# A change to a kernel

A Trainium2 kernel in raw Bass. Each change is traced through the code before it is run; then its result is given, and at the end why.

## The inputs

From the reference program:

~~~python
D_MODEL = 1024
BATCH = 1
SEQ = 1024
DEPTH = 2
DEC_BATCH = 8
DEC_SEQ = 1
PAST_LEN = 4096
PAGE_SIZE = 128
N_EVEN = (DEPTH + 1) // 2
N_ODD = DEPTH // 2
A_HEADS = 4
A_DK = 128
A_DV = 128
A_QK = A_HEADS * A_DK
A_WIDTH = A_HEADS * A_DV
A_CONV_CH = 2 * A_QK + A_WIDTH
CONV_W = 4
DELTA_CHUNK = 64
B_HEADS = 8
B_KV = 2
B_HPG = B_HEADS // B_KV
B_DH = 64
B_WIDTH = B_HEADS * B_DH
N_BRANCH = 3
B_KV_COLS = N_BRANCH * 2 * B_KV * B_DH
CMP_BLK = 32
SEL_BLK = 64
SEL_TOPK = 16
WINDOW = 512
SEL_QBLK = 64
WIN_QBLK = 128
B_SCALE = B_DH ** -0.5
EVEN_SIZES = (A_CONV_CH, A_HEADS, A_HEADS, A_WIDTH, B_WIDTH, B_KV_COLS, B_HEADS * N_BRANCH)
EVEN_IN = A_CONV_CH + 2 * A_HEADS + A_WIDTH + B_WIDTH + B_KV_COLS + B_HEADS * N_BRANCH
C_HEADS = 4
C_DK = 128
C_DV = 256
C_QK = C_HEADS * C_DK
C_WIDTH = C_HEADS * C_DV
C_LOWRANK = 16
GLA_TAU = 16.0
GLA_CHUNK = 16
ODD_SIZES = (C_QK, C_QK, C_WIDTH, C_LOWRANK, C_WIDTH)
ODD_IN = 2 * C_QK + 2 * C_WIDTH + C_LOWRANK
NEG = -1e30
~~~

The reference program's inputs, by name, type and shape:

~~~text
x_prompt: float32 [1, 1024, 1024]
x_sample: float32 [8, 1, 1024]
cache_nsa_kv: float32 [320, 1, 128, 4, 2, 64]
state_nsa_win: float32 [1, 8, 512, 2, 2, 64]
state_delta_conv: float32 [1, 8, 3, 1536]
state_delta_S: float32 [1, 8, 4, 128, 128]
state_gla_S: float32 [1, 8, 4, 128, 256]
page_table: int32 [8, 32]
w_in_even: float32 [1, 1024, 3360]
conv_w_delta: float32 [1, 4, 1536]
delta_A_log: float32 [1, 4]
delta_dt_bias: float32 [1, 4]
delta_norm_g: float32 [1, 128]
w_out_even: float32 [1, 1024, 1024]
w_in_odd: float32 [1, 1024, 3088]
w_gla_gate2: float32 [1, 16, 512]
b_gla_gate2: float32 [1, 512]
gla_norm_g: float32 [1, 256]
w_out_odd: float32 [1, 1024, 1024]
w_ffn_gate: float32 [2, 1024, 2816]
w_ffn_up: float32 [2, 1024, 2816]
w_ffn_down: float32 [2, 2816, 1024]
ln_g: float32 [2, 2, 1024]
ln_b: float32 [2, 2, 1024]
~~~

## The kernel

This version passes the check below. Parts that the changes do not touch are left out, as marked.

~~~python
import math
from contextlib import ExitStack, contextmanager
import numpy as np
import concourse.bass as bass
from concourse import mybir
from concourse.alu_op_type import AluOpType as ALU
ACT = mybir.ActivationFunctionType
F32 = mybir.dt.float32
I32 = mybir.dt.int32
F32R = mybir.dt.float32r
AX = mybir.AxisListType
P = 128
D = 1024
KD = D // P
T = 1024
TT = T // P
NS = 8
N = T + NS
# ... lines 19 to 25 left out
GV = 256
PAGES = 32
PGRP = 4
NG = PAGES // PGRP
Q_A, K_A, V_A, GATE_A, Q_B, K_CMP, V_CMP, K_SEL, V_SEL, K_WIN, V_WIN, SMALL = 0, 4, 8, 12, 16, 20, 21, 22, 23, 24, 25, 26
# ... lines 31 to 78 left out
def twin(nc, name, shape, part=None):
    offset = -(-nc.sbuf_base // 32) * 32
    rounded = list(shape)
    if part:
        offset += part[0] * N * 4
        rounded[1] = part[1] - part[0]
    with nc.sbuf_tensor(name, shape, F32) as tile:
        yield tile, nc.alloc_sbuf_tensor_at(name + "_rounded", rounded, F32R, offset=offset)
class Ring:
    def __init__(self, nc, stack, name, kn, load):
        self.nc, self.name, self.load = nc, name, load
        self.raw, self.lo = stack.enter_context(twin(nc, name + "_w", [P, 2, kn, P]))
        self.hi = stack.enter_context(nc.sbuf_tensor(name + "_w_hi", [P, 2, kn, P], F32R))
# ... lines 92 to 178 left out
def split_weights(pool, r, w_in, w_split, raw, hi, lo, steps, per, first=0):
# ... lines 180 to 188 left out
def project_even_phase(nc, r, name, chunks, load, out, small, ring):
    total = chunks[-1][1]
    flat = out[:].rearrange("p k n -> p (k n)")
    with phase(nc) as ctx:
        raw, hi, lo = ring.raw, ring.hi, ring.lo
# ... lines 194 to 303 left out
        self.ln, self.rows, self.low = ln, rows, low
# ... lines 305 to 309 left out
def chain_phase(nc, r, layer, tag, lay, load_out, reload, odd=None):
    KH = KF // 2
# ... lines 312 to 317 left out
    def at(name, shape, dt, block):
# ... lines 319 to 321 left out
    with phase(nc) as ctx:
        raw, lo = ctx.enter_context(twin(nc, tag + "_w", [P, 3 * KH, P]))
        hi = ctx.enter_context(nc.sbuf_tensor(tag + "_w_hi", [P, 3 * KH, P], F32R))
# ... lines 325 to 689 left out
        def _(act):
# ... lines 691 to 764 left out
            else:
                act.preload_act_table_set("natural_log_exp_and_others")
                for n, (_, rows) in enumerate(tiles):
# ... lines 768 to 773 left out
                    act.activation(row_stat[0:rows, n, 2:3], row_stat[0:rows, n, 1:2], ACT.Ln, bias=r.bias[0:rows, 0:1],
                                   scale=1 / D).then_inc(row_logged, 1)
                    act.wait_ge(row_logged, n + 1)
                    act.activation(row_stat[0:rows, n, 2:3], row_stat[0:rows, n, 2:3], ACT.Exp,
                                   scale=-0.5).then_inc(row_rstd, 1)
        @block.vector
        def _(v):
# ... lines 781 to 788 left out
            def fold(nm, c):
                sums = sums_a if nm is na else sums_b
                sq = nm.rows[:, :, cols(c)]
# ... lines 792 to 802 left out
            def scale(nm, c):
# ... lines 804 to 987 left out
def rows_gates_phase(nc, r):
    S = r.H[:, SMALL, :]
# ... lines 990 to 992 left out
    with phase(nc) as ctx:
        def sb(name, shape):
            return ctx.enter_context(nc.sbuf_tensor("rg_" + name, shape, F32))
        rows_, tail = sb("rows", [P, TT, 512]), sb("conv_tail", [11, 12 * P])
# ... lines 997 to 1018 left out
        def _(sp):
            def keys(s):
# ... lines 1021 to 1060 left out
        def _(pe):
# ... lines 1062 to 1078 left out
            def score(s):
                pe.wait_ge(q_spread, 1)
                pe.wait_ge(kt_kept, s + 1)
                mm = pe.matmul(r.ps[0:R, 6, :], Qs[:, s, :], KT[:, s % 2, :], start=(s == 0), stop=(s == NS - 1))
                mm.then_inc(win_scored, 1)
# ... lines 1084 to 1102 left out
        def _(act):
            def rows(n):
                _, count, cols, dst, _ = units[n]
                act.wait_ge(rows_turned, 2 * n + 1)
                act.copy(dst[0:count, :], r.ps[0:count, n % 2 * 2, :]).then_inc(rows_kept, 1)
            act.preload_act_table_set("natural_log_exp_and_others")
            act.wait_ge(tables_set, 1)
            act.activation(z[B, :], S[B, :], ACT.Exp, scale=-1.0).then_inc(beta_exped, 1)
            act.activation(z[C, :], S[C, :], ACT.Exp, scale=-1.0).then_inc(nsa_exped, 1)
# ... lines 1112 to 1116 left out
            act.activation(az[G, :], az[G, :], ACT.Exp, scale=-1.0).then_inc(abs_exped, 1)
            act.wait_ge(abs_exped, 1)
            act.activation(az[G, :], az[G, :], ACT.Ln, bias=1.0).then_inc(abs_logged, 1)
            for s in range(NS):
                act.wait_ge(k_turned, s + 1)
                if s >= 2:
                    act.wait_ge(win_scored, s - 1)
                act.copy(KT[:, s % 2, :], r.ps[:, 4 + s % 2, :]).then_inc(kt_kept, 1)
# ... lines 1125 to 1128 left out
            act.copy(r.tok[0:NS, 8, :], r.ps[0:NS, 2, 3 * NSMALL:4 * NSMALL]).then_inc(tok_kept, 1)
        @block.vector
        def _(v):
# ... lines 1132 to 1147 left out
            v.tensor_scalar(z[G, :], S[G, :], par[G, 0:1], None, ALU.add).then_inc(z_ready, 1)
# ... lines 1149 to 1160 left out
            v.reciprocal(S[Z, :], z[Z, :]).then_inc(gates_ready, 1)
# ... lines 1162 to 1172 left out
            v.tensor_copy(S[G, T:N], z[G, T:N]).then_inc(g_summed, 1)
            for n in range(7, 11):
                rows(n)
            v.wait_ge(win_scored, NS)
# ... lines 1177 to 1179 left out
def even_core_phase(nc, r):
    flat = r.H[:].rearrange("p k n -> p (k n)")
    ORDER = tuple(range(TT))
    UNITS = [(t, g) for t in ORDER for g in range(2)]
    NU = len(UNITS)
# ... lines 1185 to 1196 left out
    for t, g in UNITS[:NU]:
        first.append(first[-1] + len(sel_groups(t)) + len(win_groups(t)))
    GT = first[-1]
    with phase(nc) as ctx:
        def sb(name, shape, dt=F32):
            return ctx.enter_context(nc.sbuf_tensor("ec_" + name, shape, dt))
        at = [0]
        def room(*shape):
            n = math.prod(shape)
            at[0] += n
            assert at[0] <= KD * N
            out = r.X[:].rearrange("p k n -> p (k n)")[:, at[0] - n:at[0]]
            return out if len(shape) == 1 else out.rearrange("p (a n) -> p a n", a=shape[0])
        Psel, Pwin = (r.H[:, K_CMP:K_CMP + 2, :].rearrange("p k n -> p (k n)")[:, s:e] for s, e in
                      ((0, 1024), (1024, 1664)))
# ... lines 1212 to 1218 stand in the diff
        PTw = [room(6, P), r.H[:, V_WIN, 0:6 * P].rearrange("p (b n) -> p b n", b=6)]
        ntop, den, coef = sb("ntop", [P, 2, 3]), sb("den", [P, 2, 3]), sb("coef", [P, 2, 3])
        KP = [room(PGRP, 384) for _ in range(2)]
        KT = room(2, 512)
        tables = room((SMALL_LEVELS + 1) * 32 + (LEVELS - SMALL_LEVELS) * P)
        n32, nfull = SMALL_LEVELS * 32, (LEVELS - SMALL_LEVELS) * P
        level32 = tables[:, 0:n32].rearrange("p (l n) -> p l n", n=32)
# ... lines 1226 to 1243 stand in the diff
         o_kept, cmp_weighed) = [nc.alloc_semaphore("ec_" + s) for s in
                    ("tables_in", "means_ready", "vcb_turned", "vcb_kept", "q_ready", "sel_scored", "win_scored",
                     "sel_masked", "win_masked", "sel_top", "win_top", "sel_exped", "win_exped", "sel_coef",
                     "win_coef", "sel_scaled", "win_scaled", "turned", "kept", "o_ready", "o_kept",
# ... lines 1248 to 1260 left out
            nc.alloc_semaphore("es_" + s) for s in
            ("q_zero", "q_spread", "k_turned", "kt_kept", "pooled", "mean_kept", "sc_ready", "sc_kept", "sc_stored")]
# ... lines 1263 to 1268 stand in the diff
        s_sel = r.ps[:, 0:2, :].rearrange("p b n -> p (b n)")
        s_win = r.ps[:, 2:4, :].rearrange("p b n -> p (b n)")
        O = s_win[:, 672:672 + P]
# ... lines 1272 to 1279 left out
            return r.ps[:, b, :].rearrange("p (h n) -> p h n", h=4)
        def p_bank(lv):
# ... lines 1282 to 1287 stand in the diff
        @block.sync
        def _(sp):
# ... lines 1290 to 1294 left out
            def load_pages(n):
# ... lines 1296 to 1298 left out
                for j in range(PGRP):
                    at_ = s * PAGES + c * PGRP + j
                    page = sp.value_load(r.pages[0:1, at_:at_ + 1], min_val=0, max_val=n_pool - 1)
                    sp.dma_start(KP[s % 2][:, j, :],
                                 cache[bass.ds(page, 1), :, 0:384].squeeze(0)).then_inc(kp_in[s % 2], 16)
                    sp.dma_start(r.v_packed[s, :, c * PGRP + j, :],
                                 cache[bass.ds(page, 1), :, 384:512].squeeze(0)).then_inc(v_packed[s % 2], 16)
# ... lines 1306 to 1331 left out
            sp.dma_start(r.o_dS_p[0, 0].rearrange("h d e -> d h e"), S[:]).then_inc(stored, 16)
# ... lines 1333 to 1339 left out
        def _(pool):
# ... lines 1341 to 1352 left out
            with pool.Fori(0, TT) as c:
# ... lines 1354 to 1356 left out
                pool.tensor_copy(VT[:], r.H[:, V_A:V_A + 4, cols]).then_inc(v_copied, 1)
# ... lines 1358 to 1360 left out
                pool.tensor_tensor(KTd[:], r.H[:, K_A:K_A + 4, cols], RN[:, 4:8, :], ALU.mult).then_inc(qk_ready, 1)
                pool.wait_ge(decay_ready, c + 1)
                pool.tensor_tensor(DL[:], DL[:], upper4, ALU.mult).then_inc(dl_masked, 1)
                pool.wait_ge(dl_masked, c + 1)
                pool.tensor_tensor(DLB[:], DL[:], BB[:], ALU.mult).then_inc(dlb_ready, 1)
                pool.wait_ge(qk_ready, c + 1)
                pool.tensor_tensor(QG[:], QT[:], EG[:], ALU.mult).then_inc(qg_ready, 1)
# ... lines 1368 to 1370 left out
                pool.tensor_tensor(DT32, ident32, AM32[:, 0], ALU.subtract).then_inc(dt_updated, 1)
# ... lines 1372 to 1381 left out
                pool.wait_ge(tables_in, 128)
                gate = r.H[:, GATE_A:GATE_A + 4, cols]
# ... lines 1384 to 1411 stand in the diff
                    return
                pe.wait_ge(sel_scaled, i * NU + (j + 1))
                pe.wait_ge(kept, i * GT + (first[j] + n + 1))
                for q, b in enumerate(sel_groups(t)[n]):
                    mm = pe.transpose(r.ps[:, 4, q * P:(q + 1) * P], Psel[:, b * P:(b + 1) * P], r.ident[:])
                mm.then_inc(turned, 1)
            def turn_win(i, j, n):
# ... lines 1419 to 1421 left out
                lo = max(0, t - 4)
                pe.wait_ge(win_scaled, i * NU + (j + 1))
                pe.wait_ge(kept, i * GT + (first[j] + len(sel_groups(t)) + n + 1))
                for q, b in enumerate(win_groups(t)[n]):
                    src = Pcmp[:] if b is None else Pwin[:, (b - lo) * P:(b - lo + 1) * P]
# ... lines 1427 to 1473 left out
            def each32(b, lhs, rhs):
                pe.sem_inc(ordered, 1)
                for h in H4:
                    for g in range(4):
                        at_ = slice(32 * g, 32 * g + 32)
                        mm = pe.matmul(bank32(b)[at_, h, :], lhs[at_, h, :], rhs[at_, h, :], start=True, stop=True)
                return mm
            def delta(c, k):
                if k == 0:
# ... lines 1483 to 1485 left out
                    pe.matmul(r.ps[:, 7, :], r.ones[:], SQ[:, 4:8, :], start=True, stop=True).then_inc(sums_ready, 1)
# ... lines 1487 to 1503 left out
                elif k == 3:
# ... lines 1505 to 1507 left out
                    each(7, KTd, QT).then_inc(kk_ready, 1)
# ... lines 1509 to 1539 left out
                elif k == 18:
# ... lines 1541 to 1547 left out
                    for h in H4:
                        pe.matmul(bank(6)[:, h, :], S[:, h, :], QG[:, h, :], start=(h == 0), stop=False,
                                  skip_group_check=True)
                elif k == 19:
                    pe.wait_ge(vn_ready, c + 1)
                    for h in H4:
                        mm = pe.matmul(bank(6)[:, h, :], VN[:, h, :], QK[:, h, :], start=False, stop=True,
                                       skip_group_check=True)
                    mm.then_inc(od_ready, 1)
                    each(7, KE, VN).then_inc(ds_ready, 1)
                elif k == 20:
                    pe.wait_ge(o_squared, c + 1)
                    pe.wait_ge(s_ready, c + 2)
                    pe.matmul(r.ps[:, 7, :], r.ones[:], OS, start=True, stop=True).then_inc(o_summed, 1)
            pe.wait_ge(means_ready, 2)
            pe.transpose(r.ps[0:32, 6, 0:P], vcbT[:], r.ident[:]).then_inc(vcb_turned, 1)
            pe.wait_ge(vcb_kept, 1)
            pe.wait_ge(q_spread, 1)
            pe.wait_ge(tables_in, 128)
            pe.sem_inc(turned, 1)
# ... lines 1568 to 1574 stand in the diff
                    for u in range(HALF):
                        j = half * HALF + u
                        if u % 2 == 0:
# ... lines 1578 to 1599 left out
        def _(act):
            act.preload_act_table_set("natural_log_exp_and_others")
            def exp_sel(i, j):
# ... lines 1603 to 1606 left out
                act.wait_ge(sel_top, i * NU + (j + 1))
                act.activation(Psel[:, 0:hi], s_sel[:, 0:hi], ACT.Exp, bias=ntop[:, s, 1:2],
                               accum_out=den[:, s, 1:2]).then_inc(sel_exped, 1)
            def exp_win(i, j):
# ... lines 1611 to 1613 left out
                act.wait_ge(win_top, i * NU + (j + 1))
# ... lines 1615 to 1618 left out
            def keep(i, j, n):
# ... lines 1620 to 1622 left out
                dst, at_ = (PTs[g], 4 * n) if n < n_sel else (PTw[g], 4 * (n - n_sel))
# ... lines 1624 to 1634 left out
            def pages_kept(c, s):
                act.wait_ge(k_turned, c * NS + (s + 1))
                act.copy(KT[:, s % 2, :], r.ps[:, 5, :]).then_inc(kt_kept, 1)
            def begin(c):
                act.wait_ge(ws_ready, c + 1)
                act.wait_ge(tables_in, 128)
                act.activation(SQ[:], r.H[:, Q_A:Q_A + 8, bass.ds(c * P, P)], ACT.Square).then_inc(squared, 1)
# ... lines 1642 to 1651 left out
            def delta(c, k):
                if k == 0:
                    act.wait_ge(sums_ready, c + 1)
                    act.activation(RN[:, 0:4, :], bank(6), ACT.Ln, bias=eps128[:, 0:1])
                    act.activation(RN[:, 4:8, :], bank(7), ACT.Ln, bias=r.bias[:, 1:2]).then_inc(logged, 1)
                    act.wait_ge(logged, c + 1)
                    act.activation(RN[:], RN[:], ACT.Exp, scale=-0.5).then_inc(rn_ready, 1)
                elif k == 1:
                    act.wait_ge(decay_in, c + 1)
                    act.activation(DL[:], DL[:], ACT.Exp)
                    act.activation(EG[:], GB[:], ACT.Exp)
                    act.activation(e4[:], tk[:, 4:12], ACT.Exp).then_inc(decay_ready, 1)
                elif 5 <= k <= 16 and k % 2:
                    lv = (k - 3) // 2
                    act.wait_ge(p_ready, c * LEVELS + (lv + 1))
                    if lv < SMALL_LEVELS:
                        act.copy(PS32, bank32(p_bank(lv))).then_inc(p_kept, 1)
                    else:
                        act.copy(PS[:], bank(p_bank(lv))).then_inc(p_kept, 1)
                elif k == 17:
                    act.wait_ge(uw_ready, c + 2)
                    act.activation(WT, bank(6), ACT.Copy, scale=-1.0).then_inc(wt_kept, 1)
                elif k == 19:
                    act.wait_ge(od_ready, c + 1)
                    act.activation(OS, bank(6), ACT.Square).then_inc(o_squared, 1)
                elif k == 20:
                    act.wait_ge(o_summed, c + 1)
# ... lines 1679 to 1684 stand in the diff
            act.wait_ge(tables_in, 128)
            exp_sel(0, 0)
            with act.Fori(0, TT // 2) as i:
                for half in range(2):
                    c = i * 2 + half
                    for u in range(HALF):
                        j = half * HALF + u
                        if u == 0:
                            begin(c)
                        if u % 2 == 0:
# ... lines 1695 to 1700 stand in the diff
                        if u == 1:
                            values_scaled(c)
                        if u % 2:
# ... lines 1704 to 1710 left out
                            delta(c, step(3 * u + 2))
                        pages_kept(c, u)
                        if u == 0:
# ... lines 1714 to 1719 stand in the diff
            v.memset(Pcmp[:], 0.0)
            v.tensor_reduce(kcb[:], r.H[:, K_CMP, 0:T].rearrange("p (c j) -> p c j", j=32), AX.X, ALU.add)
# ... lines 1722 to 1730 stand in the diff
                    mm = v.tensor_copy(Q32[64 * g:64 * g + 64, :, h + 4 * g], r.H[64 * g:64 * g + 64, Q_B + h, T:N])
            mm.then_inc(q_spread, 1)
            v.wait_ge(vcb_turned, 1)
# ... lines 1734 to 1739 left out
            v.sem_inc(win_scored, 1)
            v.sem_inc(sc_stored, 16)
            for u in range(2):
# ... lines 1743 to 1760 stand in the diff
                v.wait_ge(sel_scored, i * NU + (j + 1))
                v.tensor_tensor(s_sel[:, hi - P:hi], s_sel[:, hi - P:hi], causal[:], ALU.add).then_inc(sel_masked, 1)
                v.wait_ge(sel_masked, i * NU + (j + 1))
                v.tensor_reduce(ntop[:, s, 1:2], s_sel[:, 0:hi], AX.X, ALU.max, negate=True).then_inc(sel_top, 1)
            def max_win(i, j):
                t, g = UNITS[j]
                lo, hi = spans(t)
                s, w = j % 2, hi - lo
                v.wait_ge(win_scored, i * NU + (j + 2))
                v.tensor_tensor(s_win[:, w - P:w], s_win[:, w - P:w], causal[:], ALU.add)
                if t >= 4:
                    v.tensor_tensor(s_win[:, 0:P], s_win[:, 0:P], oldest[:], ALU.add)
                v.tensor_tensor(s_win[:, 640:672], s_win[:, 640:672], cmp_add[:, t, :], ALU.add).then_inc(win_masked, 1)
                v.wait_ge(win_masked, i * NU + (j + 1))
                v.tensor_reduce(ntop[:, s, 0:1], s_win[:, 640:672], AX.X, ALU.max, negate=True)
                v.tensor_reduce(ntop[:, s, 2:3], s_win[:, 0:w], AX.X, ALU.max, negate=True).then_inc(win_top, 1)
            def weigh_sel(i, j):
                t, g = UNITS[j]
                s, hi, pos = j % 2, spans(t)[1], j // 2
                v.wait_ge(sel_exped, i * NU + (j + 2))
                v.reciprocal(coef[:, s, 1:2], den[:, s, 1:2]).then_inc(sel_coef, 1)
                v.wait_ge(sel_coef, i * NU + (j + 1))
                v.tensor_scalar(Psel[:, 0:hi], Psel[:, 0:hi], coef[:, s, 1:2], gates[:, pos % 2, g, 1:2], ALU.mult,
                                ALU.mult).then_inc(sel_scaled, 1)
            def weigh_win(i, j):
                t, g = UNITS[j]
                s, w, pos = j % 2, spans(t)[1] - spans(t)[0], j // 2
                v.wait_ge(win_exped, i * NU + (j + 2))
                v.reciprocal(coef[:, s, 0:3:2], den[:, s, 0:3:2]).then_inc(win_coef, 1)
                v.wait_ge(win_coef, i * NU + (j + 1))
# ... lines 1791 to 1799 left out
            def evict(i, j):
                t, g = UNITS[j]
                v.wait_ge(o_ready, i * TT + (j // 2 + 2))
                v.tensor_scalar(flat[:, bass.ds(i * N + (Q_B * N + t * P), P)], O, 1.0, None, ALU.mult).then_inc(o_kept, 1)
# ... lines 1804 to 1811 left out
            def begin(c):
                v.tensor_copy(tk[:, 0:4], r.tok[:, bass.ds(c, 1), R_BETA:R_BETA + 4].squeeze(1))
                v.tensor_copy(tk[:, 4:8], r.tok[:, bass.ds(c, 1), R_G:R_G + 4].squeeze(1)).then_inc(tk_ready, 1)
            def delta(c, k):
                if k == 1:
# ... lines 1817 to 1819 left out
                    v.tensor_copy(BB[:], bank(7)).then_inc(gb_kept, 1)
# ... lines 1821 to 1823 left out
                    v.tensor_tensor(tk[:, 8:12], GB[:, :, P - 1], tk[:, 4:8], ALU.subtract).then_inc(decay_in, 1)
# ... lines 1825 to 1832 left out
                elif k == 3:
                    v.wait_ge(dlb_ready, c + 1)
                    v.wait_ge(kk_ready, c + 1)
                    for g in range(4):
                        at_ = slice(32 * g, 32 * g + 32)
                        mm = v.tensor_tensor(A32[at_], own(bank(6), g), own(DLB, g), ALU.mult)
                    mm.then_inc(a32_ready, 1)
                    v.tensor_tensor(AT[:], bank(6), DLB[:], ALU.mult).then_inc(at_ready, 1)
                    v.tensor_tensor(QK[:], bank(7), DL[:], ALU.mult).then_inc(qk_kept, 1)
                elif k == 4:
                    v.wait_ge(qg_ready, c + 1)
                    v.wait_ge(p_ready, c * LEVELS + 1)
                    v.tensor_tensor(D32, ident32, bank32(6), ALU.subtract).then_inc(d_updated, 1)
                elif 6 <= k <= 16 and k % 2 == 0:
# ... lines 1847 to 1849 left out
                    if lv < LEVELS - 1:
# ... lines 1851 to 1853 left out
                        elif lv == SMALL_LEVELS - 1:
                            for g in range(4):
                                at_ = slice(32 * g, 32 * g + 32)
# ... lines 1857 to 1861 left out
                    if lv < SMALL_LEVELS - 1:
                        mm = v.tensor_tensor(DT32, DT32, bank32(p_bank(lv)), ALU.subtract)
                    elif lv == SMALL_LEVELS - 1:
                        for g in range(4):
                            at_ = slice(32 * g, 32 * g + 32)
                            mm = v.tensor_tensor(own(DT, g), DT32[at_], bank32(p_bank(lv))[at_], ALU.subtract)
                    else:
                        mm = v.tensor_tensor(DT[:], DT[:], bank(p_bank(lv)), ALU.subtract)
                    mm.then_inc(dt_updated, 1)
                elif k == 18:
                    v.wait_ge(ws_ready, c + 2)
                    v.tensor_copy(VN, bank(7)).then_inc(vn_ready, 1)
                elif k == 19:
                    v.wait_ge(ds_ready, c + 1)
                    for h in H4:
                        mm = v.scalar_tensor_tensor(out=S[:, h, :], in0=S[:, h, :], scalar=EG[:, h, P - 1:P],
                                                    in1=bank(7)[:, h, :], op0=ALU.mult, op1=ALU.add)
                    mm.then_inc(s_ready, 1)
                elif k == 20:
                    v.wait_ge(ro_ready, c + 1)
                    v.scalar_tensor_tensor(out=RO[:], in0=bank(6), scalar=ng[:, 0:1], in1=RO[:], op0=ALU.mult,
# ... lines 1883 to 1889 stand in the diff
            with v.Fori(0, TT // 2) as i:
                for half in range(2):
                    c = i * 2 + half
                    for u in range(HALF):
# ... lines 1894 to 1903 left out
                        if u > 1:
                            delta(c, step(3 * u + 1 - u % 2))
# ... lines 1906 to 1911 stand in the diff
                            delta(c, step(3 * u + 1))
                        elif u < 6:
# ... lines 1914 to 1920 stand in the diff
                            delta(c, step(3 * u + 2))
                    if half == 0:
                        scores_kept(c, HALF - 1)
                evict(i, NU - 1)
                scores_kept(i * 2 + 1, HALF - 1)
def gla_phase(nc, r, first):
# ... lines 1927 to 1931 left out
    SQ = spare[:, 1536:2048].rearrange("p (h n) -> p h n", h=4)
    SR = [x[:, u * 1024:(u + 1) * 1024].rearrange("p (h e) -> p h e", h=4) for u in range(4)]
    az = [x[:, 2048 + 1024 * u:2048 + 1024 * u + 2 * CW].rearrange("p (m n) -> p m n", m=2) for u in range(2)]
    VB = [x[:, 4096 + 1024 * u:5120 + 1024 * u].rearrange("p (h e) -> p h e", h=4) for u in range(2)]
# ... lines 1936 to 1939 left out
    with phase(nc) as ctx:
        def sb(name, shape):
            return ctx.enter_context(nc.sbuf_tensor("gl_" + name, shape, F32))
# ... lines 1943 to 1945 left out
        ATT, RO, OS, S = sb("att", [P, 4, P]), sb("ro", [P, 4, P]), sb("os", [P, 8, P]), sb("s", [P, 4, GV])
# ... lines 1947 to 1985 left out
        def shifted(level, n):
            at = (level - 1) * P
# ... lines 1988 to 1995 left out
        def _(sp):
# ... lines 1997 to 2002 left out
            def load_row(s):
                sp.dma_start(VB[s % 2], r.v_rows[s:s + 1, :].to_broadcast([P, 4 * GV])).then_inc(vb_in[s % 2], 16)
# ... lines 2005 to 2026 left out
            sp.dma_start(r.o_gS_p[0, 0].rearrange("h d e -> d h e"), S[:]).then_inc(stored, 16)
# ... lines 2028 to 2030 left out
        def _(pool):
# ... lines 2032 to 2039 left out
            def keys(n):
# ... lines 2041 to 2060 left out
            def add_squares(c):
# ... lines 2062 to 2064 left out
                sq = OS[:].rearrange("p (h e) n -> p h e n", e=2)
                pool.tensor_tensor(SQ, sq[:, :, 0, :], sq[:, :, 1, :], ALU.add).then_inc(sq_summed, 1)
            def gate(c):
                pool.wait_ge(o_scaled, c + 1)
                out = r.H[:, OR_:OR_ + 8, cols(c)]
                pool.tensor_tensor(out, OS[:], out, ALU.mult).then_inc(gated, 1)
# ... lines 2071 to 2087 left out
        def _(act):
            act.preload_act_table_set("natural_log_exp_and_others")
            act.wait_ge(gate_in, 32)
            def log_gates(c):
# ... lines 2092 to 2098 left out
                for u in range(2):
                    act.activation(az[u], az[u], ACT.Exp, scale=-1.0).then_inc(exped, 1)
# ... lines 2101 to 2103 left out
            def decays(n):
# ... lines 2105 to 2112 left out
                act.activation(EB, r.LA[:, :, cols(n)], ACT.Exp, scale=1 / 16).then_inc(eb_ready, 1)
                act.activation(EN2[:, n % 2], r.LA[:, :, cols(n)], ACT.Exp, scale=-1 / 16).then_inc(decayed, 1)
                act.wait_ge(eb_ready, n + 1)
                act.copy(ends[:, n % 2], EB.rearrange("p h (b i) -> p h b i", i=16)[:, :, :, 15]).then_inc(ends_ready, 1)
            def values(n, u):
# ... lines 2118 to 2121 left out
                act.copy(VK[:, 4 * u:4 * u + 4], bank(u)).then_inc(vk_kept, 1)
            def keys(n):
# ... lines 2124 to 2126 left out
                act.copy(KT, bank(0)).then_inc(kt_kept, 1)
            def squares(c):
# ... lines 2129 to 2131 left out
                act.activation(OS[:], pair(4), ACT.Square).then_inc(o_squared, 1)
            def norms(c):
# ... lines 2134 to 2136 left out
                act.activation(RO[:], bank(1), ACT.Ln, bias=r.bias[:, 1:2], scale=1 / GV).then_inc(o_logged, 1)
                act.wait_ge(o_logged, c + 1)
                act.activation(RO[:], RO[:], ACT.Exp, scale=-0.5).then_inc(ro_ready, 1)
            def outers(s):
                act.wait_ge(vb_in[s % 2], 16 * (s // 2 + 1))
                for h in H4:
                    mm = act.activation(VB[s % 2][:, h, :], VB[s % 2][:, h, :], ACT.Copy,
                                        scale=r.H[:, OK + h, T + s:T + s + 1])
# ... lines 2145 to 2416 left out
def sample_even_phase(nc, r, first):
# ... lines 2418 to 2423 left out
    S = x[:, 0:NS * 512].rearrange("p (s h e) -> p s h e", s=NS, h=4)
# ... lines 2425 to 2436 left out
    with phase(nc) as ctx:
        def sb(name, shape):
            return ctx.enter_context(nc.sbuf_tensor("se_" + name, shape, F32))
# ... lines 2440 to 2446 left out
        sq, rn, bb = [sb(n, [P, 8, NS]) for n in ("sq", "rn", "bb")]
# ... lines 2448 to 2607 left out
        def _(act):
            act.preload_act_table_set("natural_log_exp_and_others")
            act.activation(sq[:], r.H[:, Q_A:Q_A + 8, T:N], ACT.Square).then_inc(squared, 1)
            act.wait_ge(sums_ready, 1)
            act.activation(rn[:], cols(0, 0, 8), ACT.Ln, bias=r.bias[:, 1:2]).then_inc(logged, 1)
# ... lines 2613 to 2615 left out
            act.activation(rn[:], rn[:], ACT.Exp, scale=-0.5).then_inc(rn_ready, 1)
            act.wait_ge(kc_turned, 1)
            for u in range(2):
                act.copy(KC[u].rearrange("p s n -> p (s n)"), r.ps[:, 6 + u, :]).then_inc(kc_kept, 1)
            act.wait_ge(ks_done, 1)
            act.copy(KS[:], r.ps[:, 1, 0:P]).then_inc(ks_kept, 1)
            act.wait_ge(vn_turned, 1)
            act.copy(vrow, r.ps[0:NS, 1, :]).then_inc(vrow_kept, 1)
# ... lines 2624 to 2626 left out
            def outers(s):
# ... lines 2628 to 2630 left out
                for h in range(HEADS):
                    mm = act.activation(tmp[:, s % 2, h, :], r.ps[:, 3 + s % 2, h * P:(h + 1) * P], ACT.Copy,
                                        scale=kn[:, h, s:s + 1])
# ... lines 2634 to 2639 left out
            act.activation(SC, SC, ACT.Exp, bias=ntop[:, 1:2], scale=0.125, accum_out=den[:, 1:2]).then_inc(sc_exped, 1)
            act.activation(SW, SW, ACT.Exp, bias=ntop[:, 2:3], scale=0.125, accum_out=den[:, 2:3]).then_inc(sw_exped, 1)
            act.wait_ge(o_summed, 1)
            act.activation(ro[:], cols(2, 256, 4), ACT.Ln, bias=r.bias[:, 1:2], scale=1 / P).then_inc(o_logged, 1)
            act.wait_ge(o_logged, 1)
            act.activation(ro[:], ro[:], ACT.Exp, scale=-0.5).then_inc(ro_ready, 1)
# ... lines 2646 to 2651 left out
        def _(v):
            v.tensor_copy(qkv[:], r.H[:, Q_A:Q_A + 12, T:N]).then_inc(qkv_copied, 1)
# ... lines 2654 to 2668 left out
            v.tensor_tensor(kn[:], qkv[:, 4:8, :], rn[:, 4:8, :], ALU.mult).then_inc(normed, 1)
            v.tensor_tensor(kw[:], dec[:], bb[:, 0:4, :], ALU.mult).then_inc(weighed, 1)
            v.wait_ge(normed, 1)
            v.tensor_tensor(prod[:], qn[:], kn[:], ALU.mult).then_inc(prod_ready, 1)
            v.tensor_tensor(vn[:], qkv[:, 8:12, :], bb[:, 0:4, :], ALU.mult).then_inc(vn_ready, 1)
# ... lines 2674 to 2681 left out
            v.tensor_tensor(vn[:], vn[:], turned[:, :, 0:NS], ALU.subtract).then_inc(delta_ready, 1)
# ... lines 2683 to 2760 left out
def build(nc, a, outs):
# ... lines 2762 to 2777 left out
    r.v_packed = nc.dram_tensor("v_packed", [NS, P, PAGES, P], F32, kind="Internal").ap()
    r.sc_means = nc.dram_tensor("sc_means", [NS, PAGES, 4, 2 * P], F32, kind="Internal").ap()
    r.w_ffn_gate, r.w_ffn_up, r.w_ffn_down = a["w_ffn_gate"], a["w_ffn_up"], a["w_ffn_down"]
# ... lines 2781 to 2786 stand in the diff
        r.ones, r.ones_d = sb("ones", [P, P]), sb("ones_d", [P, P])
        r.bias = sb("bias", [P, 2])
# ... lines 2789 to 2792 left out
        def low(tag):
            return nc.sbuf_tensor("Xl_" + tag, [P, KD, N], F32R)
        def view(w):
            return w.rearrange("(k p) n -> p k n", p=P)
        def whole(w):
            half = w.shape[1] // 2
            return lambda m, u, shift: [
                ((slice(None), slice(s, s + half), slice(None)), w[:, s:s + half, bass.ds(m * P + shift, P)])
                for s in (0, half)]
        w_even = view(a["w_in_even"][0])
        def load_even(m, u, shift):
            if shift is None:
                c0 = 2056 + 64 * (m - 16)
                return [((slice(None), slice(None), slice(64 * g, 64 * g + 64)),
# ... lines 2807 to 2809 left out
        every = slice(None)
        even_small = [((every, every, slice(R_BETA, R_BETA + 4)), w_even[:, :, 1536:1540]),
                      ((every, every, slice(R_G, R_G + 4)), w_even[:, :, 1540:1544]),
                      ((every, every, slice(R_NSA, R_NSA + 24)), w_even[:, :, 3336:3360])]
        def load_out_even(m):
            cols = slice(m * P, (m + 1) * P)
            w_out = view(a["w_out_even"][0])
            tail = a["w_out_even"][0, 512:1024].rearrange("(g i p) n -> g p i n", g=2, p=64)
            return [((every, slice(0, 4), every), w_out[:, 0:4, cols]),
# ... lines 2819 to 2824 stand in the diff
            r.tail = even.enter_context(nc.sbuf_tensor("tail", [P, 12, 11], F32))
            r.pages = even.enter_context(nc.sbuf_tensor("pages", [1, NS * PAGES], I32))
# ... lines 2827 to 2830 left out
            r.tok = even.enter_context(nc.sbuf_tensor("tok", [P, 9, NSMALL], F32))
            r.srows = even.enter_context(nc.sbuf_tensor("srows", [NS, 768], F32))
            r.SW = even.enter_context(nc.sbuf_tensor("sw", [64, 516], F32))
            with nc.sbuf_tensor("VR", [P, TT, 2 * P], F32) as r.VR:
                rows_gates_phase(nc, r)
                even_core_phase(nc, r)
            view_at = lambda name, dt, block: nc.alloc_sbuf_tensor_at(name, [P, KD, P], dt, offset=base + block * N * 4)
            first = view_at("c0_first", F32, SMALL), view_at("c0_first_hi", F32R, K_WIN), view_at("c0_first_lo", F32R, SMALL)
# ... lines 2839 to 2852 left out
        r.H = H1
# ... lines 2854 to 2890 left out
~~~

## The check

Each version is built for the chip and then run in the instruction-level simulator with its race detector on. The run must end, and the outputs must be finite and agree with the reference within bounds. A version can fail by a data race, a semaphore race, a deadlock, NaN or inf, wrong values, a read of memory that it has not written, or a refusal by the build. The simulator fills memory that was never written with NaN and refuses most reads of bytes that still belong to an earlier tile.

## Change 1, to the kernel above

~~~diff
--- before.py
+++ after.py
@@ -1212,7 +1212,6 @@
         causal, oldest = sb("causal", [P, P]), sb("oldest", [P, P])
         cmp_add, cmp_one = sb("cmp_add", [P, TT, 32]), sb("cmp_one", [P, 32])
         kcb, vcbT, vcb = sb("kcb", [P, 32]), sb("vcbT", [P, 32]), sb("vcb", [32, P])
-        QS = sb("q", [P, 2, P])
         gates = sb("gates", [P, 2, 2, 3])
         Pcmp = sb("pcmp", [P, P])
         PTs = [room(8, P), r.H[:, V_SEL, 0:8 * P].rearrange("p (b n) -> p b n", b=8)]
@@ -1226,18 +1225,30 @@
         level = tables[:, n32:n32 + nfull].rearrange("p (l n) -> p l n", n=P)
         ident32 = tables[:, n32 + nfull:n32 + nfull + 32].unsqueeze(1).to_broadcast([P, 4, 32])
         A32, D32, DT32, PS32 = [room(4, 32) for _ in range(4)]
+        key_tile = lambda name, at_: nc.alloc_sbuf_tensor_at("ec_" + name, [P, T], F32R, offset=r.h_base + at_ * N * 4)
+        q_tiles = lambda name, offset: nc.alloc_sbuf_tensor_at("ec_" + name, [P, 2, P], F32R, offset=offset)
+        KSEL = [key_tile("ksel0", SMALL), key_tile("ksel1", K_SEL)]
+        KWIN = [sb("kwin0", [P, T], F32R), key_tile("kwin1", K_WIN)]
+        am = room(8 * P)
+        sel_high = nc.alloc_sbuf_tensor_at("ec_sel_high", [P, T], F32R, offset=r.x_base + (at[0] - 8 * P) * 4)
+        QQ = [q_tiles("q0", r.x_base + at[0] * 4), q_tiles("q1", r.h_base + (V_WIN * N + 6 * P) * 4)]
+        room(2 * P)
+        KCMP = [nc.alloc_sbuf_tensor_at(f"ec_kcmp{g}", [P, 32], F32R, offset=r.x_base + (at[0] + 32 * g) * 4)
+                for g in range(2)]
+        room(64)
         upper, pool32, ng = sb("upper", [P, P]), sb("pool32", [P, 32]), sb("ng", [P, 1])
         ones128, eps128 = sb("ones128", [P, P]), sb("eps128", [P, 1])
         SCs, means = sb("sc_stage", [64, 512]), sb("means", [P, 2, 2 * P])
         Q32 = sb("q32", [P, NS, 32])
-        SQ, RN = sb("sq", [P, 8, P]), sb("rn", [P, 8, P])
-        QT, KTd, VT, GB, BB, DL, DLB, EG, QG, QK, KE, VB, S = [
-            sb(n, [P, 4, P]) for n in ("qt", "kt", "vt", "gb", "bb", "dl", "dlb", "eg", "qg", "qk", "kd", "vb", "s")]
-        am = room(8 * P)
+        SQ = sb("sq", [P, 8, P])
+        RN, win_high = ctx.enter_context(twin(nc, "ec_rn", [P, 8, P]))
+        win_high = win_high[:].rearrange("p h n -> p (h n)")
+        QT, KTd, VT, GB, BB, DL, DLB, EG, QG, QK, KE, S = [
+            sb(n, [P, 4, P]) for n in ("qt", "kt", "vt", "gb", "bb", "dl", "dlb", "eg", "qg", "qk", "kd", "s")]
         AM = am.rearrange("p (u h n) -> p u h n", u=2, h=4)
         AM32 = am[:, 0:2 * P].rearrange("p (u h n) -> p u h n", u=2, h=4)
         AT, Dm, DT, PS, KBG, RO = BB, QT, KTd, DLB, VT, GB
-        WT, VN, OS = SQ[:, 0:4, :], RN[:, 0:4, :], RN[:, 4:8, :]
+        WT, VB, VN, OS = SQ[:, 0:4, :], SQ[:, 4:8, :], RN[:, 0:4, :], RN[:, 4:8, :]
         tk, e4, bg = sb("tk", [P, 12]), sb("e4", [P, 8]), sb("bg", [P, 4])
         (tables_in, means_ready, vcb_turned, vcb_kept, q_ready, sel_scored, win_scored, sel_masked, win_masked,
          sel_top, win_top, sel_exped, win_exped, sel_coef, win_coef, sel_scaled, win_scaled, turned, kept, o_ready,
@@ -1263,6 +1274,8 @@
         mean_stored = [nc.alloc_semaphore(f"es_mean_stored{u}") for u in range(2)]
         v_packed = [nc.alloc_semaphore(f"es_v_packed{u}") for u in range(2)]
         shifted = nc.alloc_semaphore("es_shifted")
+        k_rounded, k_lowered, k_ready, kc_rounded, kc_ready, q_rounded = [nc.alloc_semaphore("ec_" + s) for s in (
+            "k_rounded", "k_lowered", "k_ready", "kc_rounded", "kc_ready", "q_rounded")]
         cleared, ordered, a32_ready = [nc.alloc_semaphore("ed_" + s) for s in ("cleared", "ordered", "a32_ready")]
         kp_in = [nc.alloc_semaphore(f"es_kp_in{u}") for u in range(2)]
         block = ctx.enter_context(nc.Block())
@@ -1282,6 +1295,9 @@
             return 7 if lv % 2 else 6
         def d_bank(lv):
             return 6 if lv % 2 else 7
+        def raw_q(i, pos, rows):
+            t = ORDER[pos % TT]
+            return flat[rows, bass.ds(i * N + (pos // TT * N + Q_B * N + t * P), P)]
         def spans(t):
             lo = max(0, t - 4) * P
             return lo, (t + 1) * P
@@ -1384,28 +1400,27 @@
                 pool.tensor_tensor(gate, RO[:], gate, ALU.mult).then_inc(chunk_done, 1)
         @block.tensor
         def _(pe):
+            def score(dst, g, keys):
+                pe.matmul(dst, QQ[g][:, 0, :], keys, start=True, stop=False)
+                return pe.matmul(dst, QQ[g][:, 1, :], keys, start=False, stop=True)
             def scores_sel(i, j):
                 t, g = UNITS[j]
-                rows, pos = slice(64 * g, 64 * g + 64), j // 2
                 lo, hi = spans(t)
-                pe.wait_ge(q_ready, i * TT + (pos + 1))
+                pe.wait_ge(q_ready, i * NU + (j + 1))
                 pe.wait_ge(sel_exped, i * NU + (j + 1))
                 for s in range(0, hi, 512):
                     e = min(hi, s + 512)
-                    mm = pe.matmul(s_sel[:, s:e], QS[rows, pos % 2, :], r.H[rows, K_SEL, s:e], start=True, stop=True)
+                    mm = score(s_sel[:, s:e], g, KSEL[g][:, s:e])
                 mm.then_inc(sel_scored, 1)
             def scores_win(i, j):
                 t, g = UNITS[j]
-                rows, pos = slice(64 * g, 64 * g + 64), j // 2
                 lo, hi = spans(t)
                 pe.wait_ge(win_exped, i * NU + (j + 1))
                 pe.wait_ge(o_kept, i * TT + (j // 2 + 1))
                 for s in range(0, hi - lo, 512):
                     e = min(hi - lo, s + 512)
-                    pe.matmul(s_win[:, s:e], QS[rows, pos % 2, :], r.H[rows, K_WIN, lo + s:lo + e], start=True,
-                              stop=True)
-                pe.matmul(s_win[:, 640:672], QS[rows, pos % 2, :], kcb[rows, :], start=True,
-                          stop=True).then_inc(win_scored, 1)
+                    score(s_win[:, s:e], g, KWIN[g][:, lo + s:lo + e])
+                score(s_win[:, 640:672], g, KCMP[g][:]).then_inc(win_scored, 1)
             def turn_sel(i, j, n):
                 t, g = UNITS[j]
                 if n >= len(sel_groups(t)):
@@ -1568,7 +1583,10 @@
             pe.sem_inc(o_ready, 1)
             pe.sem_inc(uw_ready, 1)
             pe.sem_inc(ws_ready, 1)
+            pe.wait_ge(k_ready, 1)
             scores_sel(0, 0)
+            pe.wait_ge(k_ready, 2)
+            pe.wait_ge(kc_ready, 1)
             with pe.Fori(0, TT // 2) as i:
                 for half in range(2):
                     c = i * 2 + half
@@ -1679,6 +1697,21 @@
                     act.activation(RO[:], bank(7), ACT.Ln, bias=r.bias[:, 1:2], scale=1 / 128).then_inc(o_logged, 1)
                     act.wait_ge(o_logged, c + 1)
                     act.activation(RO[:], RO[:], ACT.Exp, scale=-0.5).then_inc(ro_ready, 1)
+            def round_q(i, j):
+                pos, g = j // 2 + 1, j % 2
+                own_, other = slice(64 * g, 64 * g + 64), slice(64 - 64 * g, 128 - 64 * g)
+                for rows in (other, own_):
+                    mm = act.activation(QQ[g][rows, 0, :], raw_q(i, pos, own_), ACT.Copy, scale=0.125)
+                mm.then_inc(q_rounded, 1)
+            for g in range(2):
+                round_q(0, g - 2)
+            for n, (high, tile0, tile1, raw) in enumerate(((sel_high[:], KSEL[0], KSEL[1], K_SEL),
+                                                           (win_high, KWIN[0], KWIN[1], K_WIN))):
+                act.copy(tile0[0:64, :], r.H[0:64, raw, 0:T]).then_inc(k_rounded, 1)
+                act.copy(high[64:128, :], r.H[64:128, raw, 0:T]).then_inc(k_rounded, 1)
+            for n, (tile1, raw) in enumerate(((KSEL[1], K_SEL), (KWIN[1], K_WIN))):
+                act.wait_ge(k_lowered, 2 * n + 2)
+                act.copy(tile1[64:128, :], r.H[64:128, raw, 0:T]).then_inc(k_ready, 1)
             act.sem_inc(sel_exped, 1)
             act.sem_inc(win_exped, 1)
             act.sem_inc(kept, 1)
@@ -1695,6 +1728,7 @@
                             delta(c, step(3 * u))
                         keep_sel(i, j, 0)
                         exp_win(i, j)
+                        round_q(i, j)
                         if u > 1:
                             delta(c, step(3 * u + 1 - u % 2))
                         keep_sel(i, j, 1)
@@ -1714,6 +1748,13 @@
                             delta(c, 1)
         @block.vector
         def _(v):
+            def lower_q(i, j):
+                pos, g = j // 2 + 1, j % 2
+                own_ = slice(64 * g, 64 * g + 64)
+                v.wait_ge(q_rounded, i * NU + (j + 3))
+                v.scalar_tensor_tensor(out=QQ[g][own_, 1, :], in0=raw_q(i, pos, own_), scalar=0.125,
+                                       in1=QQ[g][own_, 0, :].bitcast(F32), op0=ALU.mult,
+                                       op1=ALU.subtract).then_inc(q_ready, 1)
             v.memset(ones128[:], 128.0)
             v.memset(eps128[:], 128e-6)
             v.memset(S[:], 0.0).then_inc(s_ready, 1)
@@ -1722,9 +1763,32 @@
             v.tensor_reduce(vcbT[:], r.H[:, V_CMP, 0:T].rearrange("p (c j) -> p c j", j=32), AX.X,
                             ALU.add).then_inc(means_ready, 1)
             v.memset(Q32[:], 0.0).then_inc(q_zero, 1)
+            for g in range(2):
+                v.memset(QQ[g][64 - 64 * g:128 - 64 * g, 1, :].bitcast(F32), 0.0)
+            for g in range(2):
+                lower_q(0, g - 2)
+            for n, (high, tile0, tile1, raw) in enumerate(((sel_high[:], KSEL[0], KSEL[1], K_SEL),
+                                                           (win_high, KWIN[0], KWIN[1], K_WIN))):
+                v.wait_ge(k_rounded, 2 * n + 1)
+                v.tensor_tensor(tile0[64:128, :], r.H[0:64, raw, 0:T], tile0[0:64, :].bitcast(F32),
+                                ALU.subtract).then_inc(k_lowered, 1)
+                v.wait_ge(k_lowered, 2 * n + 1)
+                v.wait_ge(k_rounded, 2 * n + 2)
+                v.tensor_tensor(tile1[0:64, :], r.H[64:128, raw, 0:T], high[64:128, :].bitcast(F32),
+                                ALU.subtract).then_inc(k_lowered, 1)
             v.wait_ge(means_ready, 1)
             v.tensor_scalar(kcb[:], kcb[:], 1 / 32, None, ALU.mult)
             v.tensor_scalar(vcbT[:], vcbT[:], 1 / 32, None, ALU.mult).then_inc(means_ready, 1)
+            v.wait_ge(means_ready, 2)
+            for g in range(2):
+                rows = slice(64 * g, 64 * g + 64)
+                v.tensor_copy(KCMP[g][rows, :], kcb[rows, :]).then_inc(kc_rounded, 1)
+            v.wait_ge(kc_rounded, 2)
+            for g in range(2):
+                rows = slice(64 * g, 64 * g + 64)
+                mm = v.tensor_tensor(KCMP[g][64 - 64 * g:128 - 64 * g, :], kcb[rows, :], KCMP[g][rows, :].bitcast(F32),
+                                     ALU.subtract)
+            mm.then_inc(kc_ready, 1)
             v.wait_ge(q_zero, 1)
             for h in range(4):
                 for g in range(2):
@@ -1743,18 +1807,11 @@
                 v.sem_inc(mean_stored[u], 64)
             def fetch(i, pos):
                 t = ORDER[pos % TT]
-                v.tensor_scalar(QS[:, pos % 2, :], flat[:, bass.ds(i * N + (pos // TT * N + Q_B * N + t * P), P)], 0.125,
-                                None, ALU.mult).then_inc(q_ready, 1)
                 if pos < TT:
                     v.tensor_copy(gates[:, pos % 2, :, :], gate_view[:, t, :, bass.ds(i, 1), :].squeeze(2))
                 else:
                     for g in range(2):
                         v.tensor_copy(gates[:, pos % 2, g, :], r.tok[:, t, bass.ds(i * 3 + (R_NSA + 12 * g + 3), 3)])
-            def fetch_after(i, j):
-                v.wait_ge(win_scored, i * NU + (j + 2))
-                if j > NU - 4:
-                    v.wait_ge(sel_scaled, i * NU + (j + 2))
-                fetch(i, (j - 1) // 2 + 2)
             def max_sel(i, j):
                 t, g = UNITS[j]
                 s, hi = j % 2, spans(t)[1]
@@ -1883,7 +1940,6 @@
                                            op1=ALU.mult).then_inc(o_scaled, 1)
             for pos in range(2):
                 t = ORDER[pos]
-                v.tensor_scalar(QS[:, pos, :], r.H[:, Q_B, t * P:(t + 1) * P], 0.125, None, ALU.mult).then_inc(q_ready, 1)
                 v.tensor_copy(gates[:, pos, :, :], gate_view[:, t, :, 0, :])
             max_sel(0, 0)
             weigh_sel(0, 0)
@@ -1906,6 +1962,7 @@
                         weigh_win(i, j)
                         if u == 1:
                             delta(c, 2)
+                        lower_q(i, j)
                         pages_kept(c, u)
                         max_sel(i, j + 1)
                         if u % 2:
@@ -1914,7 +1971,7 @@
                             delta(c, step(3 * u + 2))
                         weigh_sel(i, j + 1)
                         if j % 2:
-                            fetch_after(i, j)
+                            fetch(i, (j - 1) // 2 + 2)
                         if u == 0:
                             delta(c, 1)
                         elif u % 2 or u == 6:
@@ -2781,6 +2838,7 @@
     with ExitStack() as ctx:
         def sb(name, shape, dt=F32):
             return ctx.enter_context(nc.sbuf_tensor(name, shape, dt))
+        r.x_base = -(-nc.sbuf_base // 32) * 32
         r.X, r.Xh = ctx.enter_context(twin(nc, "X", [P, KD, N]))
         r.ps = ctx.enter_context(nc.psum_tensor("ps", [P, 8, 512], F32))
         r.ident = sb("ident", [P, P])
@@ -2819,6 +2877,7 @@
                     ((slice(0, 64), slice(4, 8), every), tail[0][:, :, cols]),
                     ((slice(64, 128), slice(4, 8), every), tail[1][:, :, cols])]
         base = -(-nc.sbuf_base // 32) * 32
+        r.h_base = base
         r.H = ctx.enter_context(nc.sbuf_tensor("H0", [P, 27, N], F32))
         with ExitStack() as even:
             r.bufT = even.enter_context(nc.sbuf_tensor("bufT", [P, 12, 24], F32))
~~~

### Trace

1. Hunks in order.
- Allocations: `QS` goes. `KSEL`, `KWIN`, `QQ`, `KCMP` (F32R) and `sel_high` arrive. `am` moves earlier, `RN` becomes a twin with `win_high`, and `VB` moves into `SQ[:, 4:8, :]`.
- Six semaphores and `raw_q` are added.
- PE: each score becomes two matmuls; `q_ready` is counted per unit; `k_ready` and `kc_ready` waits precede the loop.
- ACT: `round_q` and the key copies.
- DVE: `lower_q`, key and mean residuals; `fetch_after` goes, and `fetch` copies gates only.
- Build: `r.x_base` and `r.h_base`.

2. Scratch in X. The printed `room` calls take 1024 (PTs), 768 (PTw), 3072 (KP) and 1024 (KT). With 7 levels, 5 of them small (an inference from the 32-blocks and k = 5..16), tables take 448. The four 32-wide tiles take 512, `am` 1024, `QQ[0]` 256 and `KCMP` 64, so 8192 in all against `KD * N` = 8256. `sel_high` sits at `at[0] - 8 * P` right after `am`, so it is exactly `am`. `QQ[0]` and `KCMP` take their offset before their `room` call, so nothing overlaps. Every size is a multiple of 32 floats. `x_base` is formed by `twin`'s own formula just before X.

3. Scratch in H. A block is 4128 bytes. `QQ[1]` takes V_WIN columns 768..1023 and `PTw[1]` takes 0..767: disjoint, and T:N is left alone. `KSEL[0]` takes SMALL columns 0..1023. Does anything still read SMALL there? The printed chunk code takes beta, g and gates from `r.tok`, and the decode gates are at T:N. The defining line of `gate_view` is left out; its indexing by t and head fits token rows. Nothing printed conflicts.

4. SBUF growth: +4096 (`kwin0`), −1024 (`QS`), −2048 (`VB`), net 1024 bytes. The printed tensors sum roughly as follows: X 33024, constants about 1.5 KiB, H 111456, even-layer tensors about 11 KiB, VR 8192, this phase about 46.9 KB. That is near 212400 of about 212,800 bytes. More exactly for the phase: `SQ`/`RN` 8192, twelve tiles 24576, `kwin0` 4096, `SCs`/`means`/`q32` 5120, the rest about 4.9 KB. About 0.4 KB remains, but lines 2789-2792 and 2827-2830 are left out, so the total cannot be closed; no printed line exceeds it.

5. In-place key split, n = 0. ACT copies raw rows 0:64 to `tile0[0:64]` (k_rounded 1) and rows 64:128 to `high` (2). DVE waits 1 and writes `tile0[64:128]` from raw rows 0:64 (k_lowered 1). It then waits k_lowered 1 and k_rounded 2 before overwriting `tile1[0:64]`, which is raw rows 0:64. Both readers of those rows have finished by then. ACT waits k_lowered 2 before rounding rows 64:128 in place, so DVE's read of them is over. For n = 1 the values are 3, 4 and 4. Each semaphore has one incrementing engine.

6. Does the order of the key copies make a cycle? ACT issues its query rounding and all four copies with no printed wait ahead, then waits. DVE waits only on those increments and on its own `k_lowered`. PE waits `k_ready` after its `vcb_kept` wait, and DVE reaches `vcb_turned` after the residuals, none of which waits on PE. No cycle. `k_ready` 1 covers both KSEL tiles, 2 both KWIN tiles, and `kc_ready` both KCMP tiles.

7. Operands. Each two-input DVE instruction here has both SBUF inputs starting in one quadrant: raw 0 with `tile0` 0, raw 64 with `high` 64, `kcb[rows]` with `KCMP[g][rows]`. The Trainium skill's VectorE page warns about inputs in different quadrants; that hazard is absent. Only outputs shift by 64. All score matmuls are F32R on both sides, into at most 512 columns of one bank. The zero halves of `QQ` are written through `.bitcast(F32)`. Would the builder want a rounding producer? Zero is exact, but whether a builder check looks at dtype is not settled by a printed line.

8. Arithmetic. Slot 0 holds high q in both row halves; slot 1 holds low q in the own half and zero in the other. Keys hold high in the own half and low in the other. The sum is qh·kh + qh·kl + ql·kh, the usual three-term split, for both g and for `KCMP`. Values should stay close to fp32.

9. Query counts. The prologue gives j = −2 and −1: pos = 0, g = 0 and 1, so q_rounded and q_ready reach 2. `lower_q(i, j)` waits i·16 + j + 3 and supplies unit j + 2. `scores_sel` of unit j + 2 waits the same number. At i = 1, j = 5: wait 24, from 2 + 16 + 6 increments. At i = 3, j = 15: 66 = 2 + 64. Exact.

10. Is `QQ[g]` overwritten while unit j still uses it? `round_q(i, j)` follows `exp_win(i, j)`, which waits `win_top`; that follows DVE's wait on `win_scored` i·16 + j + 2, whose offset matches `v.sem_inc(win_scored, 1)`. The Trainium skill's TensorE page has matmuls start and complete in program order, so the last `KCMP` score of unit j implies all its earlier scores have finished, select scores included. Slot 1 is rewritten only after `q_rounded`. Closed.

11. The last trip reads past Q. At i = 3, j = 14 and 15, pos = 8 gives block 16 + 4 = K_CMP, columns 0..127, which is `Psel`. `fetch_after` guarded this with a `sel_scaled` wait that is now gone. Does ACT read while DVE scales? `weigh_sel(3, j)` is issued on DVE before `max_win(3, j)`, and `exp_win(3, j)` waits that unit's `win_top` before `round_q`. DVE is strict FIFO, and `win_top` comes after intervening semaphore waits. The next writer, `exp_sel(3, j + 1)`, is on ACT after `round_q` and waits `sel_top` of unit j + 1, issued on DVE after `lower_q`. Both reads are ordered on both sides, and the bytes are written and finite.

12. Eviction. `round_q(i, j)` reads tile j // 2 + 1; evict of that tile needs `o_ready` for that later position, which depends on scores made from those queries. Ordered.

13. `gates` after removal of `fetch_after`: reader and writer are both DVE. At odd j the new position has the parity of (j − 1) / 2, last read by `weigh_win(i, j)` just before. The next reader is unit j + 3, with several waits between. Closed.

14. `VB` in `SQ[:, 4:8]`. The sums matmul reads the squares there; `delta(c, 0)` waits `sums_ready` at u = 0, and `values_scaled(c)` comes at u = 1. The next `begin` waits `ws_ready`, after the W·S matmul, which needs WT and thus `uw_ready`. The VB reader lines are left out; that matmul belongs to the U/W stage ahead of it.

15. `win_high` in `RN` and `sel_high` in `am`: ACT passes `k_lowered` 4 before any chunk work, and DVE has read both by then. First RN and AM writes come later.

16. PSUM. Bank 3 still gets `start=True` from scores beside `O`, as already done, and no other matmul stands between the two of a `score`; the second adds onto bits the first set.

17. The riskiest new access is the K_CMP read at i = 3, and `act.wait_ge(win_top, i * NU + (j + 1))` ahead of `round_q` closes it. What stays open is left-out space and the bitcast zero fill. The forecast is a pass.

Verdict before the run: it passes the check (chance of passing: 77 in 100).

### Result

The version passed the check. It also gave the right result on a Trainium2 chip.

## Why change 1 passed

A near version failed with a data race:

~~~text
RaceCondition: Single-core race (core 0)
WRITE(ec_ksel1_1489) without proper synchronization with prior op READ(H0) which is DVE instruction #244, but this WRITE is only synchronized with DVE instructions through #232.
Prior Instruction I-9508 : DVE TensorTensor wait:S[ec_k_rounded]>=1 out=[dt.float32r@ec_ksel0_1488_set+65536:[[1024, 64], [1, 1024]]] in=[dt.float32@H0_set+22704:[[27864, 64], [1, 1024]], dt.float32@ec_ksel0_1488_set:[[1024, 64], [1, 1024]]] op=AluOpType.subtract 
[cut]
~~~

From that version to this one:

~~~diff
--- before.py
+++ after.py
@@ -1711,5 +1711,5 @@
                 act.copy(high[64:128, :], r.H[64:128, raw, 0:T]).then_inc(k_rounded, 1)
             for n, (tile1, raw) in enumerate(((KSEL[1], K_SEL), (KWIN[1], K_WIN))):
-                act.wait_ge(k_lowered, n + 1)
+                act.wait_ge(k_lowered, 2 * n + 2)
                 act.copy(tile1[64:128, :], r.H[64:128, raw, 0:T]).then_inc(k_ready, 1)
             act.sem_inc(sel_exped, 1)
@@ -1771,5 +1771,7 @@
                                                            (win_high, KWIN[0], KWIN[1], K_WIN))):
                 v.wait_ge(k_rounded, 2 * n + 1)
-                v.tensor_tensor(tile0[64:128, :], r.H[0:64, raw, 0:T], tile0[0:64, :].bitcast(F32), ALU.subtract)
+                v.tensor_tensor(tile0[64:128, :], r.H[0:64, raw, 0:T], tile0[0:64, :].bitcast(F32),
+                                ALU.subtract).then_inc(k_lowered, 1)
+                v.wait_ge(k_lowered, 2 * n + 1)
                 v.wait_ge(k_rounded, 2 * n + 2)
                 v.tensor_tensor(tile1[0:64, :], r.H[64:128, raw, 0:T], high[64:128, :].bitcast(F32),
~~~

The riskiest edit is the in-place key split: `KSEL[1]` and `KWIN[1]` lie on the raw key blocks `K_SEL` and `K_WIN` of `r.H`. Raw rows 0:64 feed `tile0[64:128]`; then `tile1[0:64, :]` overwrites those rows.

Between its two DVE subtracts the near version waited only on ACT's `k_rounded`; no wait there was on the first subtract's own completion. Its message names the read: the TensorTensor writing `ec_ksel0`, reading `H0_set+22704`, 64 rows. 22704 is 22 × 1032, the raw `K_SEL` block, rows 0:64. The conflicting write is to `ec_ksel1`. The message is cut before its instruction; the next DVE subtract is the only printed write to those rows of that tile, and the wait that the repair adds stands directly before it.

Here the first subtract carries `.then_inc(k_lowered, 1)`, and `v.wait_ge(k_lowered, 2 * n + 1)` stands before the second. With two increments per trip, ACT's wait becomes `2 * n + 2`, so 2 and 4.

The deciding rule comes from the message and the repair: between two DVE instructions the race detector does not take program order as ordering a read before an overwrite. The Trainium skill's VectorE page measures stale same-engine read-after-write. For this write-after-read its model would hold the second subtract, whose inputs start in another quadrant; no chip run of the near version is shown.

The trace in hindsight. The forecast was right. Step 5 decided it: it names the overwrite of raw rows 0:64 by `tile1[0:64]` and closes it with `k_lowered` 1, the wait that the near version lacks; the values 1, 2, 2 and then 3, 4, 4 recount correctly. 

Left-out lines carried step 3 (`gate_view`), step 10 (unit order on PE), step 14 (readers of `VB`) and the unseen tensors in step 4; step 2's level count was an inference. The pass settles the space doubt of step 4 and the bitcast zero fill of step 7: the build accepted both.

To carry over. When a tile is laid over the raw data it is computed from, list every other instruction that reads the overwritten rows, those on the writing engine included, and find the wait, explicit drain or barrier that puts each read before the overwrite. When an increment is added to that semaphore, recount every other wait on it.
